# A change to a kernel

A Trainium2 kernel in raw Bass. Each change is traced through the code before it is run; then its result is given, and at the end why.

## The inputs

From the reference program:

~~~python
D_MODEL = 2048
BATCH = 1
SEQ = 256
DEPTH = 2
DEC_BATCH = 8
DEC_SEQ = 8
PAST_LEN = 2048
PAGE_SIZE = 128
M_HEADS = 8
M_DQK = D_MODEL // (2 * M_HEADS)
M_DV = D_MODEL // M_HEADS
M_CHUNK = 64
GATE_CAP = 15.0
H_DK = 128
H_HEADS = D_MODEL // H_DK
H_DV = D_MODEL // H_HEADS
H_FDIM = H_HEADS * H_DK
H_CHUNK = 32
FF_DIM = -(-8 * D_MODEL // (3 * 256)) * 256
N_MLSTM = (DEPTH + 1) // 2
N_HGRN = DEPTH // 2
M_IN = 2 * M_HEADS * M_DQK + 2 * M_HEADS * M_DV + 2 * M_HEADS
H_IN = 2 * H_FDIM + 2 * H_HEADS * H_DV
EPS = 1e-6
kernel_name = 'hybrid_mlstm_hgrn2_step'
_drawn_inputs = setup_inputs
def setup_inputs(seed: int = 0) -> dict:
    key = jax.random.key(seed)
    ks = jax.random.split(key, 24)
    nrm = jax.random.normal
    f32 = jnp.float32
    return {
        'x_prompt': nrm(ks[0], (BATCH, SEQ, D_MODEL), f32),
        'x_sample': nrm(ks[1], (DEC_BATCH, DEC_SEQ, D_MODEL), f32),
        'state_mlstm_C': 0.5 * nrm(ks[2], (N_MLSTM, DEC_BATCH, M_HEADS, M_DQK, M_DV), f32),
        'state_mlstm_n': jnp.abs(nrm(ks[3], (N_MLSTM, DEC_BATCH, M_HEADS, M_DQK), f32)),
        'state_mlstm_m': nrm(ks[4], (N_MLSTM, DEC_BATCH, M_HEADS), f32),
        'state_hgrn_S': 0.5 * nrm(ks[5], (N_HGRN, DEC_BATCH, H_HEADS, H_DK, H_DV), f32),
        'norm_mix_g': 1.0 + 0.02 * nrm(ks[6], (DEPTH, D_MODEL), f32),
        'norm_ffn_g': 1.0 + 0.02 * nrm(ks[7], (DEPTH, D_MODEL), f32),
        'norm_final_g': 1.0 + 0.02 * nrm(ks[8], (D_MODEL,), f32),
        'mlstm_w_in': nrm(ks[9], (N_MLSTM, D_MODEL, M_IN), f32) * D_MODEL ** -0.5,
        'mlstm_b_gates': jnp.concatenate([0.1 * nrm(ks[10], (N_MLSTM, M_HEADS), f32),
                                          3.0 + 3.0 * jax.random.uniform(ks[11], (N_MLSTM, M_HEADS), f32)], axis=-1),
        'mlstm_head_norm_g': 1.0 + 0.02 * nrm(ks[12], (N_MLSTM, M_HEADS * M_DV), f32),
        'mlstm_w_out': nrm(ks[13], (N_MLSTM, M_HEADS * M_DV, D_MODEL), f32) * (M_HEADS * M_DV) ** -0.5,
        'hgrn_w_in': nrm(ks[14], (N_HGRN, D_MODEL, H_IN), f32) * D_MODEL ** -0.5,
        'hgrn_lower_bounds': 0.1 * nrm(ks[15], (DEPTH, H_FDIM), f32),
        'hgrn_g_norm_g': 1.0 + 0.02 * nrm(ks[16], (N_HGRN, H_HEADS * H_DV), f32),
        'hgrn_w_out': nrm(ks[17], (N_HGRN, H_HEADS * H_DV, D_MODEL), f32) * (H_HEADS * H_DV) ** -0.5,
        'ffn_w_up': nrm(ks[18], (DEPTH, D_MODEL, 2 * FF_DIM), f32) * D_MODEL ** -0.5,
        'ffn_w_down': nrm(ks[19], (DEPTH, FF_DIM, D_MODEL), f32) * FF_DIM ** -0.5,
    }
def setup_inputs(seed=0):
    import zlib
    import numpy as np
    out = dict(_drawn_inputs(seed))
    spreads = {}
    factors = {'norm_final_g': 8.181,
     'mlstm_head_norm_g': 3.888,
     'hgrn_g_norm_g': 21.439,
     'norm_ffn_g': 2.93}
    for name, (base, spread) in spreads.items():
        noise = np.random.default_rng([zlib.crc32(name.encode()), seed]).standard_normal(out[name].shape)
        drawn = base * np.exp(spread * noise) if base else spread * noise
        out[name] = __import__('jax').numpy.asarray(drawn.astype(out[name].dtype))
    for name, factor in factors.items():
        out[name] = (out[name] * factor).astype(out[name].dtype)
    return out
~~~

## The kernel

This version passes the check below. Parts that the changes do not touch are left out, as marked.

~~~python
from contextlib import ExitStack
import concourse.bass as bass
from concourse import mybir
P = 128
D = 2048
KT = D // P
TP = 256
NB, TB = 8, 8
TS = NB * TB
T = TP + TS
ROW_GROUPS = 4
TW = T + TS
MH, MDV = 8, 256
# ... lines 14 to 20 left out
QK_SCALE = float(P) ** -0.5
# ... lines 22 to 36 left out
def plan(w_m_in, w_m_out, w_h_in, w_h_out, w_up, w_down):
    phases, raw = [], [0, 0, 0, 0]
    def add(name, iters, per, k, weights, row0, columns, ring=4, banks=2):
# ... lines 40 to 58 left out
def need(engine, semaphore, value):
    if not isinstance(value, int) or value > 0:
        engine.wait_ge(semaphore, value)
def trunk(nc, x_prompt, x_sample, C_in, n_in, m_in, S_in, norm_mix_g, norm_ffn_g, norm_final_g,
# ... lines 63 to 68 left out
    with ExitStack() as ctx:
# ... lines 70 to 72 left out
        def sem(name):
            return ctx.enter_context(nc.semaphore(name))
        x = sb("x", [P, KT, T])
        h_hi = sb("h_hi", [P, KT, T], F32R)
        h_lo = sb("h_lo", [P, KT, T], F32R)
        g_hi = sb("g_hi", [P, KT, T], F32R)
        g_lo = sb("g_lo", [P, KT, T], F32R)
        raw = sb("raw", [P, 4, KT * P])
        w_hi = sb("w_hi", [P, 2, KT * P], F32R)
        w_lo = sb("w_lo", [P, 2, KT * P], F32R)
        ident = sb("ident", [P, P])
        ones = sb("ones", [P, P])
# ... lines 85 to 91 left out
        gains = sb("gains", [P, 7 * KT])
# ... lines 93 to 105 left out
        arena = sb("arena", [P, ARENA])
# ... lines 107 to 134 left out
        rows_em, head_rows = g_lo[:, KT - 1, :], g_lo[:, KT - 2, 0:P]
        carve = Carve()
        x_tok = carve(3, D)
        vec_rows = carve(P, parts=7 * KT)
        bound_rows = carve(P, parts=2 * KT)
        n_rows = carve(P, parts=TS)
        wg_raw = carve(KT, 2 * MH)
# ... lines 142 to 150 stand in the diff
        rows8 = carve(NROWS, parts=MH)
        carve = Carve()
        kT, qT = carve(TW), carve(T)
        vT, oT = carve(2, TW), carve(2, T)
# ... lines 155 to 170 left out
        C = raw[:, 3, :].rearrange("p (b v) -> p b v", b=NB)
        carve = Carve()
# ... lines 173 to 186 left out
        S = carve(NB, P)
# ... lines 188 to 191 left out
        carve = Carve()
        fa, f_sig, f_full = carve(2, T), carve(2, T), carve(2, T)
        fu = carve(T)
        carve = Carve()
        y_tok = carve(3, D)
        y_T = carve(2, T)
        y_end = carve.at
# ... lines 199 to 204 stand in the diff
        hi_done, lo_done = sem("hi_done"), sem("lo_done")
        gemm_done, evac_done = sem("gemm_done"), sem("evac_done")
        X_PARTS = ((0, 4), (4, 10), (10, KT))
        x_landed = [sem(f"x_landed{i}") for i in range(len(X_PARTS))]
        gains_landed, vectors_landed, wg_landed = sem("gains_landed"), sem("vectors_landed"), sem("wg_landed")
        ones_ready, consts_ready, masks_ready = sem("ones_ready"), sem("consts_ready"), sem("masks_ready")
        x_turned, cols_turned, cols_kept = sem("x_turned"), sem("cols_turned"), sem("cols_kept")
        wg_zero, wg_hi_ready, wg_lo_ready = sem("wg_zero"), sem("wg_hi_ready"), sem("wg_lo_ready")
        lb_diff, lb_exp = sem("lb_diff"), sem("lb_exp")
# ... lines 214 to 219 stand in the diff
        m_row, m_turned, m_kept, m_expo, m_weights = sem("m_row"), sem("m_turned"), sem("m_kept"), sem("m_expo"), sem("m_weights")
        m_wk, m_vturned, m_vkept, m_qw = sem("m_wk"), sem("m_vturned"), sem("m_vkept"), sem("m_qw")
        m_scores, m_att, m_num, m_abs, m_hs = sem("m_scores"), sem("m_att"), sem("m_num"), sem("m_abs"), sem("m_hs")
        m_sq, m_sig, m_sum, m_rstd, m_gated = sem("m_sq"), sem("m_sig"), sem("m_sum"), sem("m_rstd"), sem("m_gated")
        m_old, m_old_kept, g_old, g_old_kept = sem("m_old"), sem("m_old_kept"), sem("g_old"), sem("g_old_kept")
        m_sums, m_sq_sum = sem("m_sums"), sem("m_sq_sum")
        m_new0, m_new1, m_vhalf = sem("m_new0"), sem("m_new1"), sem("m_vhalf")
        m_Cp, m_C0, m_C1 = sem("m_Cp"), sem("m_C0"), sem("m_C1")
        C_landed, C_stored = sem("C_landed"), sem("C_stored")
        n_turned, n_done, n_stored = sem("n_turned"), sem("n_done"), sem("n_stored")
        g_fsig, g_f, g_logf = sem("g_fsig"), sem("g_f"), sem("g_logf")
        g_sums, g_exps, g_factors = sem("g_sums"), sem("g_exps"), sem("g_factors")
        g_diff, g_pairexp = [sem(f"g_diff{i}") for i in range(3)], [sem(f"g_pairexp{i}") for i in range(3)]
        g_pair = [sem(f"g_pair{i}") for i in range(3)]
        g_p, g_c = [sem(f"g_products{i}") for i in range(3)], [sem(f"g_copied{i}") for i in range(3)]
        g_ikept, g_kkept, g_ihalf, g_o, g_sq, g_sum, g_rstd = (sem("g_" + n) for n in ("ikept", "kkept", "ihalf", "o", "sq", "sum", "rstd"))
        g_S, g_full, g_hi_done, g_gated = sem("g_S"), sem("g_full"), sem("g_hi_done"), sem("g_gated")
        S_landed, S_stored = sem("S_landed"), sem("S_stored")
        f_a, f_sig_done, f_hidden = sem("f_a"), sem("f_sig_done"), sem("f_hidden")
        y_gained, y_turned, y_kept = sem("y_gained"), sem("y_turned"), sem("y_kept")
        y_scaled_dve, y_scaled_act, y_stored = sem("y_scaled_dve"), sem("y_scaled_act"), sem("y_stored")
        def apart(engine):
            engine.sem_inc(passed, 1)
# ... lines 243 to 254 left out
        def split_high(act, ph, it, s):
            n = ph.base + it * ph.per + s
            act.wait_ge(raw_landed[s % ph.ring], ph.landed(it, s) * 16)
            need(act, gemm_done, n - 1)
            for half in range(2):
                part = half_of(ph, half)
                act.activation(w_hi[:, s % 2, part], raw[:, s % ph.ring, part], ACT.Copy).then_inc(hi_done, 1)
        def split_low(dve, ph, it, s):
            n = ph.base + it * ph.per + s
            for half in range(2):
                part = half_of(ph, half)
                dve.wait_ge(hi_done, 2 * n + half + 1)
                dve.tensor_tensor(w_lo[:, s % 2, part], raw[:, s % ph.ring, part],
                                  w_hi[:, s % 2, part].bitcast(F32), ALU.subtract).then_inc(lo_done, 1)
        def product_steps(pe, ph, s, ks, hi, lo, before_k=None):
            out = bank[s % ph.banks][:, 0:T]
            for k in ks:
                if before_k:
                    before_k(k)
                tile_hi = w_hi[:, s % 2, k * P:(k + 1) * P]
                tile_lo = w_lo[:, s % 2, k * P:(k + 1) * P]
                pe.matmul(out, tile_hi, hi[:, k, :], start=(k == 0), stop=False)
                pe.matmul(out, tile_hi, lo[:, k, :], start=False, stop=False)
                last = pe.matmul(out, tile_lo, hi[:, k, :], start=False, stop=(k == ph.k - 1))
            return last
        def products(pe, ph, it, s, hi, lo, before_k=None):
            n = ph.base + it * ph.per + s
            for half in range(2):
                pe.wait_ge(lo_done, 2 * n + half + 1)
                ks = range(half * ph.k // 2, (half + 1) * ph.k // 2)
                last = product_steps(pe, ph, s, ks, hi, lo, before_k)
            last.then_inc(gemm_done, 1)
        NORM_GAIN = (GAIN_MIX[0], GAIN_FFN[0], GAIN_MIX[1], GAIN_FFN[1], None)
        def x_tile_act(act, r, j, parity):
            act.wait_ge(x_done, r * KT + j + 1)
            apart(act)
            if NORM_GAIN[r] is not None:
                act.activation(h_hi[:, bass.ds(j, 1), :], x[:, bass.ds(j, 1), :], ACT.Copy,
                               scale=gains[:, bass.ds(NORM_GAIN[r] + j, 1)]).then_inc(x_hi_done, 1)
            need(act, sumsq_ready, r * KT + j - 1)
            apart(act)
            act.activation(square[:, parity, :], x[:, bass.ds(j, 1), :], ACT.Square).then_inc(x_sq_done, 1)
        def x_tile_dve(dve, r, j, parity, first):
            if NORM_GAIN[r] is not None:
                dve.wait_ge(x_hi_done, r * KT + j + 1)
                dve.scalar_tensor_tensor(h_lo[:, bass.ds(j, 1), :], x[:, bass.ds(j, 1), :],
                                         gains[:, bass.ds(NORM_GAIN[r] + j, 1)],
                                         h_hi[:, bass.ds(j, 1), :].bitcast(F32),
                                         ALU.mult, ALU.subtract).then_inc(x_lo_done, 1)
            dve.wait_ge(x_sq_done, r * KT + j + 1)
            if first:
                dve.tensor_scalar(sumsq, square[:, parity, :], 1.0, None, ALU.mult).then_inc(sumsq_ready, 1)
            else:
                dve.tensor_tensor(sumsq, sumsq, square[:, parity, :], ALU.add).then_inc(sumsq_ready, 1)
            dve.drain()
            if r == 4:
                need(dve, y_turned, j - 1)
                apart(dve)
                dve.tensor_scalar(y_T[:, parity:parity + 1, :], x[:, bass.ds(j, 1), :],
                                  gains[:, bass.ds(GAIN_FINAL + j, 1)], None, ALU.mult).then_inc(y_gained, 1)
        def norm_pe(pe, r):
            pe.wait_ge(sumsq_ready, (r + 1) * KT)
            pe.matmul(MX[5][:, 0:T], ones[:, :], sumsq, start=True, stop=True).then_inc(sum_done, 1)
        def norm_act(act, r, evacuated):
            act.preload_act_table_set(EXP_LN_SET)
            need(act, evac_done, evacuated)
            act.wait_ge(sum_done, r + 1)
            act.activation(rstd[:, :], MX[5][:, 0:T], ACT.Ln, scale=1.0 / D, bias=eps_col[:, :])
            act.drain()
            act.activation(rstd[:, :], rstd[:, :], ACT.Exp, scale=-0.5).then_inc(rstd_ready, 1)
        M_IN, M_OUT, H_IN, H_OUT = by_name["m_in"], by_name["m_out"], by_name["h_in"], by_name["h_out"]
# ... lines 326 to 334 left out
        def _(sp):
            for q, (j0, j1) in enumerate(X_PARTS):
                for b, (src, n) in enumerate(((x_prompt[0, 0:P, :], P), (x_prompt[0, P:TP, :], P),
# ... lines 338 to 344 stand in the diff
                        sp.wait_ge(C_stored, MH * 32)
                    load_tile(sp, ph, 0, s)
                if ph.iters > 1:
                    with sp.Fori(1, ph.iters) as it:
                        for s in range(ph.per):
                            load_tile(sp, ph, it, s)
            for part in range(2):
                c = slice(part * D // 2, (part + 1) * D // 2)
                for b, (dst, n) in enumerate(((y_prompt[0, 0:P, :], P), (y_prompt[0, P:TP, :], P),
                                              (y_sample.rearrange("a b d -> (a b) d"), TS))):
                    if b == 1:
                        sp.wait_ge(y_scaled_act, part + 1)
                    else:
                        sp.wait_ge(y_scaled_dve, 2 * part + (1 if b == 0 else 2))
                    sp.dma_start(dst[:, c], y_tok[0:n, b, c]).then_inc(y_stored, 16)
            sp.wait_ge(y_stored, 96)
        @block.gpsimd
        def _(pool):
            C_src, C_dst = C_in[0].rearrange("b h c v -> h c b v"), C_out[0].rearrange("b h c v -> h c b v")
# ... lines 364 to 402 left out
            pool.tensor_tensor(quarters[:, 0:4], quarters[:, 0:4], quarters[:, 4:8], ALU.add)
            pool.drain()
# ... lines 405 to 411 stand in the diff
            for v, n, l in levels:
                pool.memset(v, 1.0)
# ... lines 414 to 429 left out
            for j in range(1, ROW_GROUPS):
                pool.tensor_tensor(tree[:, :, 0:32], tree[:, :, 0:32], tree[:, :, 32 * j:32 * j + 32], ALU.add)
                pool.drain()
            for b in range(3):
                pool.tensor_copy(tree_mask[:, :, 32 * b:32 * b + 32], tree[:, :, 0:32])
            pool.drain()
# ... lines 436 to 441 stand in the diff
            pool.wait_ge(m_stored, 32)
            def store_C(h):
                pool.wait_ge(m_C1, h + 1)
                apart(pool)
                at = h
                pool.dma_start(C_dst[bass.ds(at, 1)], C).then_inc(C_stored, 16)
                pool.dma_start(C_prompt[0, 0, bass.ds(at, 1)], C_p).then_inc(C_stored, 16)
                pool.wait_ge(C_stored, 32 * (h + 1))
                apart(pool)
            with pool.Fori(0, MH - 1) as h:
                store_C(h)
                pool.dma_start(C, C_src[bass.ds(h + 1, 1)]).then_inc(C_landed, 16)
            store_C(MH - 1)
            pool.wait_ge(n_done, 1)
            pool.dma_start(n_out[0].rearrange("b h c -> (b h) c"), n_stage[0:TS, :]).then_inc(n_stored, 16)
            pool.dma_start(n_prompt[0, 0], n_stage[TS:TS + MH, :]).then_inc(n_stored, 16)
            pool.wait_ge(n_stored, 32)
            pool.wait_ge(evac_done, H_IN.base + 1)
            pool.dma_start(S, S_src[0]).then_inc(S_landed, 16)
            def store_S(h):
                pool.wait_ge(g_S, h + 1)
                apart(pool)
                at = h
                pool.dma_start(S_dst[bass.ds(at, 1)], S).then_inc(S_stored, 16)
                pool.dma_start(S_prompt[0, 0, bass.ds(at, 1)], S_p).then_inc(S_stored, 16)
# ... lines 467 to 469 left out
                store_S(h)
                pool.dma_start(S, S_src[bass.ds(h + 1, 1)]).then_inc(S_landed, 16)
# ... lines 472 to 477 stand in the diff
                           (5 * KT, mlstm_head_norm_g.rearrange("l (k p) -> (l k) p", p=P)),
                           (6 * KT, hgrn_g_norm_g.rearrange("l (k p) -> (l k) p", p=P))):
# ... lines 480 to 492 stand in the diff
                for p0 in (0, 32):
                    act.activation(t_gate[p0:p0 + MH], z_gate[p0:p0 + MH], ACT.Tanh, scale=1.0 / CAP,
# ... lines 495 to 497 left out
                act.activation(t_gate[32:32 + MH], t_gate[32:32 + MH], ACT.Exp, scale=-CAP)
                act.drain()
# ... lines 500 to 506 stand in the diff
                act.activation(rows8[:, R_DECAY:R_EM], rows8[:, R_DECAY:R_EM], ACT.Exp).then_inc(gates_exp, 1)
                act.drain()
                act.activation(rows_main[0:MH], rows8[:, 0:R_EM], ACT.Copy)
                act.activation(rows_em[0:MH], rows8[:, R_EM:], ACT.Copy).then_inc(rows_hi, 1)
            def m2(h):
                act.wait_ge(m_turned, h + 1)
                need(act, m_C1, h)
                act.activation(k_tok, MX[2][:, 0:3 * P].rearrange("p (a b) -> p a b", a=3), ACT.Copy)
                act.activation(em, MX[1][:, 0:T], ACT.Copy)
                act.preload_act_table_set(EXP_LN_SET)
                act.wait_ge(m_expo, h + 1)
                act.activation(spread[:, :], MX[0][:, T:T + NB + TS], ACT.Copy).then_inc(m_kept, 1)
                act.activation(att, att, ACT.Exp, scale=-1.0).then_inc(m_weights, 1)
            def m4(h):
                act.wait_ge(m_vturned, h + 1)
                for i in range(2):
                    last = act.activation(v_tok[:, :, i * P:(i + 1) * P],
                                          MX[2 + i][:, 0:3 * P].rearrange("p (a b) -> p a b", a=3), ACT.Copy)
                last.then_inc(m_vkept, 1)
            def m6(h):
                act.wait_ge(m_old, h + 1)
                act.activation(old_tok, MX[5][:, 0:MDV], ACT.Copy).then_inc(m_old_kept, 1)
                act.wait_ge(m_num, h + 1)
                act.activation(den, MX[1][:, 0:T], ACT.Abs).then_inc(m_abs, 1)
                act.wait_ge(evac_done, M_IN.base + 6 * h + 6)
                act.activation(oT, oT, ACT.Sigmoid).then_inc(m_sig, 1)
                act.wait_ge(m_hs, h + 1)
                act.activation(vT[:, :, 0:T], hs, ACT.Square).then_inc(m_sq, 1)
            def m7(h):
                act.preload_act_table_set(EXP_LN_SET)
                act.wait_ge(m_sum, h + 1)
                act.activation(m_rs, MX[1][:, 0:T], ACT.Ln, scale=1.0 / MDV, bias=eps_col[:, :])
                act.drain()
# ... lines 540 to 561 stand in the diff
                act.wait_ge(y_turned, j + 1)
                apart(act)
                tile = MX[parity]
                at = j * P if isinstance(j, int) else act.snap(j * P)
                act.activation(y_tok[:, 0:2, bass.ds(at, P)], tile[:, 0:TP].rearrange("p (b c) -> p b c", b=2), ACT.Copy)
                act.activation(y_tok[0:TS, 2:3, bass.ds(at, P)],
                               tile[0:TS, TP:TP + P].rearrange("p (b c) -> p b c", b=1), ACT.Copy).then_inc(y_kept, 1)
# ... lines 569 to 699 left out
            act.wait_ge(sum_done, 5)
# ... lines 701 to 703 left out
            for p0, cols in ((P, slice(0, 2)), (TS, slice(2, 3))):
                last = act.activation(rstd_cols[0:p0, cols], rstd_cols[0:p0, cols], ACT.Exp, scale=-0.5)
            last.then_inc(rstd_ready, 1)
            act.drain()
            for part in range(2):
                c = slice(part * D // 2, (part + 1) * D // 2)
# ... lines 710 to 733 stand in the diff
                dve.drain()
                for v, fill in ((sum_restart, 0.0), (max_restart, -FAR)):
                    dve.memset(v[0:MH, 0:1], fill)
                    dve.memset(v[0:MH, TP:T:TB], fill)
                dve.wait_ge(cols_turned, 2)
                dve.tensor_copy(bound_cols[:, 2:4, :], bank[3][:, 0:2 * KT].rearrange("p (l k) -> p l k", l=2))
                dve.tensor_copy(n_cols[:, :, :], bank[3][:, 2 * KT:2 * KT + TS].rearrange("p (b h) -> p b h", b=NB))
# ... lines 741 to 743 left out
                dve.wait_ge(rstd_ready, 1)
# ... lines 745 to 747 left out
                dve.drain()
                dve.tensor_tensor(bounds[:, 0, :], bound_cols[:, 2, :], bound_cols[:, 3, :], ALU.max)
                dve.drain()
# ... lines 751 to 756 stand in the diff
                dve.wait_ge(gates_capped, 1)
                dve.tensor_scalar(row_w[0:MH, 0:T], t_gate[32:32 + MH], -1.0, None, ALU.mult)
                dve.tensor_scalar(row_a[0:MH, 0:T], t_gate[0:MH], CAP, None, ALU.mult)
                dve.drain()
                dve.tensor_tensor_scan(row_b[0:MH], sum_restart[0:MH], row_w[0:MH, 0:T], 0.0, ALU.mult, ALU.add)
                dve.drain()
                dve.tensor_tensor(row_a[0:MH, 0:T], row_a[0:MH, 0:T], row_b[0:MH], ALU.subtract)
# ... lines 764 to 784 left out
                dve.tensor_tensor(rows8[:, R_INTER:R_EM].rearrange("p (b t) -> p b t", b=NB),
                                  m0[:, :].rearrange("p (b a) -> p b a", a=1).to_broadcast((MH, NB, TB)), M_seq,
                                  ALU.subtract).then_inc(gates_summed, 1)
            def lower_bounds():
# ... lines 789 to 801 left out
            def keep_gate_columns():
                dve.wait_ge(rows_turned, 1)
                turned = MX[1][:, 0:2 * 3 * MH].rearrange("p (w b h) -> p w b h", w=2, b=3)
                dve.tensor_copy(gate_cols[:, :, :, :], turned).then_inc(rows_kept, 1)
                dve.wait_ge(rows_hi, 1)
                for rows, cols in ((rows_main, slice(0, R_EM)), (rows_em, slice(R_EM, NROWS))):
                    last = dve.tensor_tensor(rows[32:32 + MH], rows8[:, cols], rows[0:MH].bitcast(F32), ALU.subtract)
                last.then_inc(rows_ready, 1)
                dve.drain()
                dve.memset(v_tok[:, 0:2, MDV:MDV + 1], 1.0)
                dve.memset(q_old, 0.0)
                dve.drain()
# ... lines 814 to 821 left out
            def m_evac(h, s):
                dve.wait_ge(gemm_done, M_IN.base + 6 * h + s + 1)
                if s < 3:
                    out, scale = ((kT, QK_SCALE), (vT[:, 0, :], None), (vT[:, 1, :], None))[s]
                    evac_twice(out, s % 2, scale).then_inc(evac_done, 1)
                else:
                    evac_scaled((qT, oT[:, 0, :], oT[:, 1, :])[s - 3], s % 2).then_inc(evac_done, 1)
            def head_col(v, h):
                return v[:, bass.ds(h, 1)]
            def m1(h):
                need(dve, m_turned, h)
                dve.tensor_scalar(head_rows, ones[:, :], head_of_row[:, bass.ds(h, 1)], None, ALU.mult).then_inc(m_row, 1)
            def m2(h):
                dve.wait_ge(m_turned, h + 1)
                for out, src, blk in ((slice(0, TP), slice(0, TP), 0), (slice(TP, TP + P), slice(P, TP), 1),
                                      (slice(TP + P, TP + P + TS), slice(TP, T), 2)):
                    last = dve.scalar_tensor_tensor(att[:, out], MX[0][:, src], gate_cols[:, 0, blk, bass.ds(h, 1)],
                                                    penal[:, out], ALU.subtract, ALU.max)
                last.then_inc(m_expo, 1)
                dve.wait_ge(m_kept, h + 1)
                for blk in range(3):
                    last = dve.tensor_scalar(wk[:, blk, :], k_tok[:, blk, :], gate_cols[:, 1, blk, bass.ds(h, 1)], None, ALU.mult)
                last.then_inc(m_wk, 1)
            def m4(h):
                dve.drain()
                dve.tensor_tensor(qw, qT[:, TP:T], spread[:, NB:], ALU.mult)
                dve.tensor_tensor(one_by_one(q_old), by_group(qT[:, TP:T]), by_group(spread[:, NB:]), ALU.mult)
                dve.drain()
                dve.tensor_tensor(qn.rearrange("p (b t) -> p b t", b=NB), qw.rearrange("p (b t) -> p b t", b=NB),
                                  n_cols[:, :, bass.ds(h, 1)].to_broadcast((P, NB, TB)), ALU.mult).then_inc(m_qw, 1)
            def m5(h):
                dve.wait_ge(m_scores, h + 1)
                dve.wait_ge(m_weights, h + 1)
                dve.tensor_tensor(att, att, MX[0][:, 0:TP + P + TS], ALU.mult).then_inc(m_att, 1)
                dve.drain()
                dve.tensor_tensor(att_sums[:, 0:P], att[:, P:TP], att[:, TP:TP + P], ALU.add)
                dve.tensor_tensor(att_sums[:, P:], att[:, TP + P:], qn, ALU.add).then_inc(m_sums, 1)
                dve.wait_ge(m_vkept, h + 1)
                for u in range(2):
                    last = dve.tensor_scalar(v_half[:, u * MDV:(u + 1) * MDV], v_tok[:, 2, 0:MDV], half_mask[:, u:u + 1], None, ALU.mult)
                last.then_inc(m_vhalf, 1)
# ... lines 863 to 868 left out
            def m6(h):
# ... lines 870 to 884 left out
                dve.tensor_tensor(n_new[:, 0:NB * MH].rearrange("p (b h) -> p b h", b=NB)[:, :, bass.ds(h, 1)],
                                  n_kept.rearrange("p (b a) -> p b a", a=1),
                                  MX[4][:, MDV + 8:MDV + 8 + NB].rearrange("p (b a) -> p b a", a=1), ALU.add).then_inc(m_Cp, 1)
                dve.wait_ge(m_sq, h + 1)
                dve.tensor_tensor(vT[:, 0, 0:T], vT[:, 0, 0:T], vT[:, 1, 0:T], ALU.add).then_inc(m_sq_sum, 1)
            def m7(h):
# ... lines 891 to 901 left out
                for i in range(2):
                    last = dve.tensor_tensor(g_lo[:, bass.ds(h * 2 + i, 1), :], oT[:, i:i + 1, :],
                                             g_hi[:, bass.ds(h * 2 + i, 1), :].bitcast(F32), ALU.subtract)
# ... lines 905 to 908 left out
            def m8(h):
                new_C(2)
# ... lines 911 to 936 stand in the diff
                j = it * 4 + s
                dve.wait_ge(gemm_done, ph.base + j + 1)
                add = dve.tensor_tensor(x[:, bass.ds(j, 1), :], x[:, bass.ds(j, 1), :],
                                        bank[s % ph.banks][:, 0:T].rearrange("p (a t) -> p a t", a=1), ALU.add)
                add.then_inc(evac_done, 1)
                if r is not None:
                    dve.wait_ge(evac_done, ph.base + j + 1)
                    dve.sem_inc(x_done, 1)
# ... lines 945 to 960 left out
            def ffn(layer, r_in, previous):
                for g, (first, n) in enumerate(GROUPS):
                    up, down = by_name[f"up{layer}{g}"], by_name[f"down{layer}{g}"]
                    pairs = layer * (FF // P) + first
                    def evac(it, s):
                        u, pair = s // 2, it * 2 + s // 2
                        dve.wait_ge(gemm_done, up.base + it * 4 + s + 1)
                        if s % 2 == 0:
                            evac_scaled(fa[:, u, :], s).then_inc(evac_done, 1)
                            dve.wait_ge(evac_done, up.base + it * 4 + s + 1)
                            dve.sem_inc(f_a, 1)
                            return
                        evac_scaled(fu, s).then_inc(evac_done, 1)
# ... lines 974 to 1007 left out
            def h_evac(h, s):
# ... lines 1009 to 1011 left out
                else:
                    out, scale = ((hf, None), (hg, None), (hq, QK_SCALE))[s]
# ... lines 1014 to 1138 left out
            def h_body(it, one_back, two_back):
                for s in range(4):
                    split_low(dve, H_IN, it, s)
                    if s:
                        h_evac_late = s - 1
                        if not (s == 3 and one_back is not None):
                            if s == 1 and one_back is None:
                                dve.wait_ge(rstd_ready, 3)
# ... lines 1147 to 1176 left out
            dve.wait_ge(rstd_ready, 5)
            for part in range(2):
                c = slice(part * D // 2, (part + 1) * D // 2)
                for b, n in ((0, P), (2, TS)):
                    dve.tensor_scalar(y_tok[0:n, b, c], y_tok[0:n, b, c], rstd_cols[0:n, b:b + 1], None,
                                      ALU.mult).then_inc(y_scaled_dve, 1)
# ... lines 1183 to 1197 stand in the diff
                    pe.transpose(bank[2][:, 0:7 * KT], vec_rows, ident[0:7 * KT, 0:7 * KT]).then_inc(cols_turned, 1)
                k = j - behind
                if k < 0:
                    continue
                if k == 0:
# ... lines 1203 to 1214 stand in the diff
            def rows_to_columns():
                pe.wait_ge(gates_exp, 1)
                for which, row in ((0, row_a), (1, row_w)):
                    for b in range(3):
                        src = row[0:MH, b * P:(b + 1) * P]
                        last = pe.transpose(MX[1][:, which * 3 * MH + b * MH:which * 3 * MH + (b + 1) * MH],
                                            src, ident[0:MH, 0:MH])
                last.then_inc(rows_turned, 1)
# ... lines 1223 to 1227 left out
            def m1(h):
                pe.wait_ge(m_row, h + 1)
                need(pe, m_rstd, h)
                need(pe, m_C0, h)
                pe.wait_ge(rows_ready, 1)
                pe.matmul(MX[0][:, 0:R_EM], head_rows, rows_main, start=True, stop=True)
                pe.matmul(MX[1][:, 0:T], head_rows, rows_em, start=True, stop=True)
                pe.wait_ge(evac_done, M_IN.base + 6 * h + 1)
                turn(2, kT).then_inc(m_turned, 1)
            def m3(h):
                pe.wait_ge(m_kept, h + 1)
                need(pe, m_C1, h)
                pe.wait_ge(evac_done, M_IN.base + 6 * h + 3)
                turn(2, vT[:, 0, :])
                turn(3, vT[:, 1, :]).then_inc(m_vturned, 1)
            def m4(h):
                pe.wait_ge(m_expo, h + 1)
                pe.wait_ge(evac_done, M_IN.base + 6 * h + 4)
                pe.matmul(MX[0][:, 0:TP], kT[:, 0:P], qT[:, 0:TP], start=True, stop=True)
                pe.matmul(MX[0][:, TP:TP + P], kT[:, P:TP], qT[:, P:TP], start=True, stop=True)
                pe.matmul(MX[0][:, TP + P:TP + P + TS], kT[:, TP:TW], qT[:, TP:T], start=True, stop=True).then_inc(m_scores, 1)
# ... lines 1249 to 1257 left out
            def old_states(h, k):
                if k == 6:
                    pe.wait_ge(m_qw, h + 1)
                    pe.wait_ge(C_landed, 16 * (h + 1))
                    for u in range(2):
                        for g in range(ROW_GROUPS):
                            last = pe.matmul(MX[5][group(g), 0:MDV], old_queries(q_old, g, u), C[:, 2 * g + u, :],
                                             start=(u == 0), stop=(u == 1), skip_group_check=True)
                    last.then_inc(m_old, 1)
            def m5(h):
# ... lines 1268 to 1282 left out
            def m6(h):
                pe.wait_ge(m_sq_sum, h + 1)
                pe.matmul(MX[1][:, 0:T], ones[:, :], vT[:, 0, 0:T], start=True, stop=True).then_inc(m_sum, 1)
                pe.wait_ge(m_vhalf, h + 1)
                need(pe, m_C1, h)
# ... lines 1288 to 1303 stand in the diff
                pe.wait_ge(y_gained, j + 1)
                need(pe, y_kept, j - 1)
                for b, n in enumerate((P, P, TS)):
                    last = pe.transpose(MX[parity][0:n, b * P:(b + 1) * P], y_T[:, parity, b * P:b * P + n], ident[:, :])
# ... lines 1308 to 1317 left out
            def ffn(layer, r_in):
                for g, (first, n) in enumerate(GROUPS):
                    up, down = by_name[f"up{layer}{g}"], by_name[f"down{layer}{g}"]
                    def x_ready(k):
                        pe.wait_ge(x_lo_done, r_in * KT + k + 1)
# ... lines 1323 to 1336 left out
            pe.transpose(MX[0][0:(NB + 1) * MH, 0:P], n_new[:, :], ident[:, :]).then_inc(n_turned, 1)
# ... lines 1338 to 1431 left out
            def last_heads(tile, k):
                at = (tile, k)
# ... lines 1434 to 1482 left out
~~~

## The check

Each version is built for the chip and then run in the instruction-level simulator with its race detector on. The run must end, and the outputs must be finite and agree with the reference within bounds. A version can fail by a data race, a semaphore race, a deadlock, NaN or inf, wrong values, a read of memory that it has not written, or a refusal by the build. The simulator fills memory that was never written with NaN and refuses most reads of bytes that still belong to an earlier tile. The race detector takes semaphore waits and drains, with what follows from them, as order. Queue order serves between TensorE's matmuls and transposes, except in the row-tile case below; on another engine it does not order a compute instruction's write after an earlier compute instruction's read, whatever the distance. It also counts as data races, when nothing orders them, two engines on one PSUM bank and 32-partition quadrant, reads included; two matmuls from different row tiles of one tiling mode into one bank and quadrant; and two Pool instructions in which different Q7 cores both read or both write the same 16 partitions, the cores being counted from each operand's start partition. A wait on an engine's compute instruction covers its earlier compute instructions. Most reads of SBUF or PSUM bytes last written under another tensor's name are refused, padding included.

## Change 1, to the kernel above

~~~diff
--- before.py
+++ after.py
@@ -142,9 +142,12 @@
         sumsq = carve(T)
         square = carve(2, T)
         bound_cols = carve(4, KT)
+        sq_cols, sq_sums = carve(6), carve(3)
+        sq_diag = square.rearrange("p a t -> p (a t)")[:, 0:TP + TS]
         tree = carve(len(LEVELS), P)
         assert carve.at <= ARENA - (TP + P + TS)
         carve = Carve()
+        carve.at = 2 * TW + 2 * TW + 2 * T
         z_gate, t_gate, row_b = carve(T), carve(T), carve(T)
         row_a, row_w = carve(TW), carve(TW)
         sum_restart, max_restart = carve(T), carve(T)
@@ -199,6 +202,13 @@
         assert y_end <= ARENA - (TP + P + TS)
         bank = [ctx.enter_context(nc.psum_tensor(f"bank{i}", [P, 512], F32)) for i in range(8)]
         MX = bank[2:8]
+        TURNED = bank[4:7]
+        SQUARES_AT = (5, 6, 7, 8, 10, 11)
+        TILE_0_AT = {11: (0, 3), 12: (3, 6), 13: (6, 9), 14: (9, 12), 15: (12, 14), 16: (14, 15), 17: (15, 16)}
+        WARM_UP = 12
+        squares_out = [v[:, half * D // 2:(half + 1) * D // 2] for v in (raw[:, 3, :], g_hi[:, 7:14, :].rearrange("p a t -> p (a t)"),
+                                                                        g_lo[:, 7:14, :].rearrange("p a t -> p (a t)")) for half in range(2)]
+        gw_hi, gw_lo = (v[:, 0:7, :].rearrange("p a t -> p (a t)")[:, 0:KT * P] for v in (g_hi, g_lo))
         NEW_C, NEW_S = (0, 2, 3, 5), (0, 1, 2, 3)
         raw_landed = [sem(f"raw_landed{i}") for i in range(4)]
         passed = sem("passed")
@@ -214,6 +224,7 @@
         gates_done = sem("gates_done")
         rows_hi, rows_ready = sem("rows_hi"), sem("rows_ready")
         gates_scaled, gates_capped, gates_summed, gates_exp = sem("gates_scaled"), sem("gates_capped"), sem("gates_summed"), sem("gates_exp")
+        sq_cols_ready, sq_diag_ready = sem("sq_cols_ready"), sem("sq_diag_ready")
         rows_turned, rows_kept, m_stored = sem("rows_turned"), sem("rows_kept"), sem("m_stored")
         x_done, x_hi_done, x_sq_done, x_lo_done = sem("x_done"), sem("x_hi_done"), sem("x_sq_done"), sem("x_lo_done")
         sumsq_ready, sum_done, rstd_ready = sem("sumsq_ready"), sem("sum_done"), sem("rstd_ready")
@@ -338,7 +349,6 @@
                                               (x_sample.rearrange("a b d -> (a b) d"), TS))):
                     part = slice(j0 * P, j1 * P)
                     sp.dma_start(x_tok[0:n, b, part], src[:, part]).then_inc(x_landed[q], 16)
-            sp.dma_start(wg_raw, mlstm_w_in[0].rearrange("(k p) m -> p k m", p=P)[:, :, 3 * D:3 * D + 2 * MH]).then_inc(wg_landed, 16)
             for ph in phases:
                 for s in range(ph.per):
                     if ph is M_OUT and s == 3:
@@ -405,7 +415,6 @@
             pool.tensor_tensor(half_mask[:, :], quarters[:, 0:2], quarters[:, 2:4], ALU.add)
             pool.memset(restart[:, 0:TP:SEG], 0.0)
             pool.memset(restart[:, TP:T:TB], 0.0).then_inc(consts_ready, 1)
-            pool.dma_start(C, C_src[0]).then_inc(C_landed, 16)
             levels = [(tree[:, i, :].rearrange("p (n h r) -> p n h r", h=2, r=l)[:, :, 1, :], P // (2 * l), l)
                       for i, l in enumerate(LEVELS[1:])]
             diag = tree[:, len(LEVELS) - 1, :]
@@ -436,6 +445,8 @@
             sample = tree_mask[:, :, 2 * 32:]
             pool.affine_select(out=sample, in_=sample, pattern=[[0, len(LEVELS)], [0, 32]], compare_op=ALU.is_ge,
                                fill=0.0, base=TS - 1, channel_multiplier=-1).then_inc(masks_ready, 1)
+            pool.wait_ge(sq_cols_ready, 1)
+            pool.dma_start(C, C_src[0]).then_inc(C_landed, 16)
             pool.wait_ge(gates_summed, 1)
             pool.dma_start(m_prompt[0].rearrange("a h -> h a"), row_m[0:MH, TP - 1:TP]).then_inc(m_stored, 16)
             pool.dma_start(m_out[0].rearrange("b h -> h b"), row_m[0:MH, TP + TB - 1:T:TB]).then_inc(m_stored, 16)
@@ -472,6 +483,7 @@
             store_S(HH - 1)
         @block.scalar
         def _(act):
+            act.dma_start(wg_raw, mlstm_w_in[0].rearrange("(k p) m -> p k m", p=P)[:, :, 3 * D:3 * D + 2 * MH]).then_inc(wg_landed, 16)
             for row, v in ((0, norm_mix_g.rearrange("l (k p) -> (l k) p", p=P)),
                            (2 * KT, norm_ffn_g.rearrange("l (k p) -> (l k) p", p=P)),
                            (4 * KT, norm_final_g.rearrange("(k p) -> k p", p=P)),
@@ -480,13 +492,27 @@
                 act.dma_start(vec_rows[row:row + v.shape[0], :], v).then_inc(gains_landed, 16)
             act.wait_ge(cols_kept, 1)
             for j in range(KT):
-                x_tile_act(act, 0, j, j % 2)
+                act.wait_ge(x_turned, j + 1)
+                act.activation(h_hi[:, j, :], TURNED[j % 3][:, 0:T], ACT.Copy, scale=gains[:, j:j + 1]).then_inc(x_hi_done, 1)
                 if j == 0:
                     act.wait_ge(wg_landed, 16)
                     act.wait_ge(wg_zero, 2)
-                    wide = w_hi[:, 1, :].rearrange("p (k m) -> p k m", k=KT)
+                    wide = gw_hi.rearrange("p (k m) -> p k m", k=KT)
                     act.activation(wide[:, :, 0:MH], wg_raw[:, :, 0:MH], ACT.Copy)
                     act.activation(wide[:, :, 32:32 + MH], wg_raw[:, :, MH:], ACT.Copy).then_inc(wg_hi_ready, 1)
+                if j in SQUARES_AT:
+                    b, half = divmod(SQUARES_AT.index(j), 2)
+                    n = (P, P, TS)[b]
+                    for q in range(len(X_PARTS)):
+                        act.wait_ge(x_landed[q], 48)
+                    last = act.activation(squares_out[SQUARES_AT.index(j)][0:n], x_tok[0:n, b, half * D // 2:(half + 1) * D // 2],
+                                          ACT.Square, accum_out=sq_cols[0:n, 2 * b + half:2 * b + half + 1])
+                    if j == SQUARES_AT[-1]:
+                        last.then_inc(sq_cols_ready, 1)
+                if j == 9:
+                    split_high(act, M_IN, 0, 0)
+            act.sem_inc(x_sq_done, KT)
+            split_high(act, M_IN, 0, 1)
             act.wait_ge(consts_ready, 1)
             def gate_rows():
                 act.wait_ge(gates_scaled, 1)
@@ -500,7 +526,7 @@
                 act.activation(t_gate[32:32 + MH], t_gate[32:32 + MH], ACT.Ln, bias=ones[32:32 + MH, 0:1]).then_inc(gates_capped, 1)
                 act.wait_ge(lb_diff, 1)
                 act.activation(bound_cols[:, 0:2, :], bound_cols[:, 0:2, :], ACT.Exp).then_inc(lb_exp, 1)
-                split_high(act, M_IN, 0, 2)
+                split_high(act, M_IN, 0, 3)
                 act.wait_ge(gates_summed, 1)
                 act.activation(rows8[:, R_EM:R_EM + T], row_m[0:MH], ACT.Exp, scale=-1.0)
                 act.activation(row_w[0:MH], row_w[0:MH], ACT.Exp)
@@ -540,22 +566,22 @@
                 act.activation(m_rs, m_rs, ACT.Exp, scale=-0.5).then_inc(m_rstd, 1)
             def m_body(it, before):
                 for s in range(6):
-                    if not (s in (1, 2) and isinstance(it, int)):
-                        split_high(act, M_IN, it, s)
-                    if s == 0 and isinstance(it, int):
-                        act.wait_ge(gates_done, 1)
-                        split_high(act, M_IN, it, 1)
-                        norm_act(act, 0, 0)
-                        gate_rows()
-                    if s == 0 and before is not None:
+                    split_high(act, M_IN, it, s)
+                    if s == 0:
                         m6(before)
-                    if s == 1 and before is not None:
+                    if s == 1:
                         m7(before)
                     if s == 2:
                         m2(it)
                     if s == 4:
                         m4(it)
-            m_body(0, None)
+            norm_act(act, 0, 0)
+            split_high(act, M_IN, 0, 2)
+            gate_rows()
+            split_high(act, M_IN, 0, 4)
+            m2(0)
+            split_high(act, M_IN, 0, 5)
+            m4(0)
             with act.Fori(1, MH) as it:
                 m_body(it, it - 1)
             def keep_y(j, parity):
@@ -710,24 +736,35 @@
                 act.activation(y_tok[:, 1, c], y_tok[:, 1, c], ACT.Copy, scale=rstd_cols[:, 1:2]).then_inc(y_scaled_act, 1)
         @block.vector
         def _(dve):
-            dve.memset(w_hi[:, 1, :].bitcast(F32), 0.0).then_inc(wg_zero, 1)
-            dve.memset(w_lo[:, 1, :].bitcast(F32), 0.0).then_inc(wg_zero, 1)
+            dve.memset(gw_hi.bitcast(F32), 0.0).then_inc(wg_zero, 1)
+            dve.memset(gw_lo.bitcast(F32), 0.0).then_inc(wg_zero, 1)
+            dve.memset(sq_cols, 0.0)
             dve.wait_ge(cols_turned, 1)
             dve.tensor_copy(gains[:, :], bank[2][:, 0:7 * KT]).then_inc(cols_kept, 1)
             dve.drain()
-            for j in range(KT + 1):
-                if j < KT:
-                    dve.wait_ge(x_turned, j + 1)
-                    dve.tensor_copy(x[:, j, :], bank[j % 2][:, 0:T]).then_inc(x_done, 1)
-                if j > 0:
-                    x_tile_dve(dve, 0, j - 1, (j - 1) % 2, j == 1)
-                if j == 1:
+            for j in range(KT):
+                dve.wait_ge(x_hi_done, j + 1)
+                dve.scalar_tensor_tensor(h_lo[:, j, :], TURNED[j % 3][:, 0:T], gains[:, j:j + 1], h_hi[:, j, :].bitcast(F32),
+                                         ALU.mult, ALU.subtract).then_inc(x_lo_done, 1)
+                dve.tensor_copy(x[:, j, :], TURNED[j % 3][:, 0:T]).then_inc(x_done, 1)
+                if j == 0:
                     dve.wait_ge(wg_hi_ready, 1)
-                    lo_wide = w_lo[:, 1, :].rearrange("p (k m) -> p k m", k=KT)
-                    hi_wide = w_hi[:, 1, :].rearrange("p (k m) -> p k m", k=KT).bitcast(F32)
+                    lo_wide = gw_lo.rearrange("p (k m) -> p k m", k=KT)
+                    hi_wide = gw_hi.rearrange("p (k m) -> p k m", k=KT).bitcast(F32)
                     dve.tensor_tensor(lo_wide[:, :, 0:MH], wg_raw[:, :, 0:MH], hi_wide[:, :, 0:MH], ALU.subtract)
                     dve.tensor_tensor(lo_wide[:, :, 32:32 + MH], wg_raw[:, :, MH:], hi_wide[:, :, 32:32 + MH],
                                       ALU.subtract).then_inc(wg_lo_ready, 1)
+                if j == 10:
+                    split_low(dve, M_IN, 0, 0)
+                if j == 13:
+                    dve.wait_ge(sq_cols_ready, 1)
+                    dve.tensor_tensor(sq_sums, sq_cols[:, 0:6:2], sq_cols[:, 1:6:2], ALU.add)
+                    dve.drain()
+                    for b, n in enumerate((P, P, TS)):
+                        last = dve.tensor_scalar(sq_diag[:, b * P:b * P + n], ident[:, 0:n], sq_sums[:, b:b + 1], None, ALU.mult)
+                    last.then_inc(sq_diag_ready, 1)
+            dve.sem_inc(sumsq_ready, KT)
+            split_low(dve, M_IN, 0, 1)
             def gate_rows():
                 dve.memset(sum_restart[0:MH], 1.0)
                 dve.memset(max_restart[0:MH], 0.0)
@@ -751,6 +788,7 @@
                 for l in range(2):
                     last = dve.tensor_tensor(bound_cols[:, l, :], bound_cols[:, 2 + l, :], bounds[:, 0, :], ALU.subtract)
                 last.then_inc(lb_diff, 1)
+                split_low(dve, M_IN, 0, 2)
                 dve.memset(rows_main.bitcast(F32), 0.0)
                 dve.memset(rows_em.bitcast(F32), 0.0)
                 dve.tensor_tensor(head_of_row[:, :], ident[:, 0:MH], ident[:, 32:32 + MH], ALU.add)
@@ -911,26 +949,34 @@
                 new_C(3).then_inc(m_C1, 1)
             def m_body(it, before):
                 for s in range(6):
-                    if not (s in (1, 2) and isinstance(it, int)):
-                        split_low(dve, M_IN, it, s)
-                    if s == 0 and isinstance(it, int):
-                        split_low(dve, M_IN, it, 1)
-                        gate_rows()
-                        split_low(dve, M_IN, 0, 2)
-                        lower_bounds()
-                        keep_gate_columns()
-                    if s == 0 and before is not None:
+                    split_low(dve, M_IN, it, s)
+                    if s == 0:
                         m_evac(before, 5)
                         m6(before)
-                    if s == 1 and before is not None:
+                    if s == 1:
                         m7(before)
-                    if s == 2 and before is not None:
+                    if s == 2:
                         m8(before)
                     if s:
                         m_evac(it, s - 1)
                     if s in (1, 2, 4, 5):
                         {1: m1, 2: m2, 4: m4, 5: m5}[s](it)
-            m_body(0, None)
+            dve.wait_ge(rstd_ready, 1)
+            m_evac(0, 0)
+            gate_rows()
+            m_evac(0, 1)
+            split_low(dve, M_IN, 0, 3)
+            lower_bounds()
+            keep_gate_columns()
+            m1(0)
+            m_evac(0, 2)
+            split_low(dve, M_IN, 0, 4)
+            m_evac(0, 3)
+            m2(0)
+            split_low(dve, M_IN, 0, 5)
+            m_evac(0, 4)
+            m4(0)
+            m5(0)
             with dve.Fori(1, MH) as it:
                 m_body(it, it - 1)
             def x_evac(ph, r, it, s):
@@ -1183,15 +1229,17 @@
         @block.tensor
         def _(pe):
             pe.wait_ge(ones_ready, 1)
-            behind = 3
+            for _ in range(WARM_UP):
+                pe.matmul(bank[1][:, 0:P], ones[:, :], ones[:, :], start=True, stop=True)
+            behind = 2
             for j in range(KT + behind):
                 if j < KT:
                     for q, (j0, j1) in enumerate(X_PARTS):
                         if j == j0:
                             pe.wait_ge(x_landed[q], 48)
-                    need(pe, x_done, j - 1)
+                    need(pe, x_done, j - 2)
                     for b, n in enumerate((P, P, TS)):
-                        last = pe.transpose(bank[j % 2][:, b * P:b * P + n], x_tok[0:n, b, j * P:(j + 1) * P], ident[0:n, 0:n])
+                        last = pe.transpose(TURNED[j % 3][:, b * P:b * P + n], x_tok[0:n, b, j * P:(j + 1) * P], ident[0:n, 0:n])
                     last.then_inc(x_turned, 1)
                 if j == 0:
                     pe.wait_ge(gains_landed, 80)
@@ -1203,12 +1251,24 @@
                     pe.wait_ge(wg_lo_ready, 1)
                     pe.wait_ge(cols_kept, 1)
                 pe.wait_ge(x_lo_done, k + 1)
-                hi, lo = w_hi[:, 1, k * P:(k + 1) * P], w_lo[:, 1, k * P:(k + 1) * P]
+                hi, lo = gw_hi[:, k * P:(k + 1) * P], gw_lo[:, k * P:(k + 1) * P]
                 pe.matmul(MX[0][:, 0:T], hi, h_hi[:, k, :], start=(k == 0), stop=False)
                 pe.matmul(MX[0][:, 0:T], hi, h_lo[:, k, :], start=False, stop=False)
                 last = pe.matmul(MX[0][:, 0:T], lo, h_hi[:, k, :], start=False, stop=(k == KT - 1))
-            last.then_inc(gates_done, 1)
-            norm_pe(pe, 0)
+                if k == KT - 1:
+                    last.then_inc(gates_done, 1)
+                if j == 16:
+                    pe.wait_ge(sq_diag_ready, 1)
+                    for b, n in enumerate((P, P, TS)):
+                        last = pe.matmul(MX[5][:, b * P:b * P + n], ones[:, :], sq_diag[:, b * P:b * P + n], start=True, stop=True)
+                    last.then_inc(sum_done, 1)
+                if j in TILE_0_AT:
+                    k0_, k1_ = TILE_0_AT[j]
+                    for k in range(k0_, k1_):
+                        if k % (KT // 2) == 0:
+                            pe.wait_ge(lo_done, 2 * k // KT + 1)
+                        last = product_steps(pe, M_IN, 0, (k,), h_hi, h_lo)
+            last.then_inc(gemm_done, 1)
             pe.wait_ge(vectors_landed, 80)
             pe.transpose(bank[3][:, 0:2 * KT], bound_rows, ident[0:2 * KT, 0:2 * KT])
             pe.transpose(bank[3][:, 2 * KT:2 * KT + TS], n_rows, ident[0:TS, 0:TS]).then_inc(cols_turned, 1)
@@ -1288,16 +1348,22 @@
                 new_C().then_inc(m_new1, 1)
             def m_body(it, before):
                 for s in range(6):
-                    if s == 2 and isinstance(it, int):
-                        pe.wait_ge(evac_done, 1)
                     products(pe, M_IN, it, s, h_hi, h_lo, (lambda k: old_states(it, k)) if s == 5 else None)
-                    if s == 1 and isinstance(it, int):
-                        rows_to_columns()
-                    if s == 0 and before is not None:
+                    if s == 0:
                         m6(before)
                     if s in (1, 3, 4, 5):
                         {1: m1, 3: m3, 4: m4, 5: m5}[s](it)
-            m_body(0, None)
+            products(pe, M_IN, 0, 1, h_hi, h_lo)
+            pe.wait_ge(evac_done, 1)
+            products(pe, M_IN, 0, 2, h_hi, h_lo)
+            products(pe, M_IN, 0, 3, h_hi, h_lo)
+            rows_to_columns()
+            m1(0)
+            products(pe, M_IN, 0, 4, h_hi, h_lo)
+            m3(0)
+            m4(0)
+            products(pe, M_IN, 0, 5, h_hi, h_lo, lambda k: old_states(0, k))
+            m5(0)
             with pe.Fori(1, MH) as it:
                 m_body(it, it - 1)
             def turn_y(j, parity):
~~~

### Trace

1. Hunks in order.
 - Arena: `sq_cols` (6 words), `sq_sums` (3), `sq_diag` over `square`. Gate rows start at word 2176.
 - Names: `TURNED` = banks 4, 5, 6; `squares_out` in raw slot 3 and tiles 7:14 of g_hi and g_lo; `gw_hi`, `gw_lo` in tiles 0:7.
 - Two semaphores: `sq_cols_ready`, `sq_diag_ready`.
 - SP loses the `wg_raw` load and ACT gains it. Pool's first C load moves behind `sq_cols_ready`.
 - ACT: h_hi comes straight from PSUM, with six accumulating Squares, split_high 0 and 1 early, and head 0 unrolled.
 - DVE: h_lo and x from `TURNED`, the diagonal, early splits, head 0 unrolled.
 - PE: warm-up into bank 1, `behind` 2, row sums into bank 7, tile 0 inside the loop, head 0 unrolled.

2. Arena. T=320, TW=384. The first carve is x_tok 0:6144, vec_rows to 6272, bound_rows 6400, n_rows 6528, wg_raw 6784, sumsq 7104, square 7744, bound_cols 7808, new columns 7817, then tree. Growth is 9 words (36 bytes). ARENA and LEVELS are left out, so the assert cannot be summed. The gate carve runs z_gate 2176, t_gate 2496, row_b 2816, row_a 3136, row_w 3520, restarts 3904 to 4544, then rows8. With R_EM = 320+8+64 = 392 from the `spread` copy, NROWS = 712 and rows8 ends at 5256. That is inside x_tok and below bound_rows, which PE still transposes afterwards.

3. Why 2176: kT 0:384, qT 704, vT 1472, oT 2112. Does `m_evac(0, 0)` or `m_evac(0, 1)` now hit live gate rows? They write 0:384 and 704:1088. Neither overlaps. Does kT overwrite an x_tok still being read? PE's transposes precede the `gemm_done` increment, and ACT's Squares precede `sq_cols_ready`, awaited at DVE j=13. Both readers are covered.

4. Later head buffers may lie over 2176:5256 (left out). In `keep_gate_columns`, the v_tok and q_old memsets follow `rows_turned` (PE's reads of row_a, row_w), `rows_hi` (ACT's reads) and `dve.drain()` (DVE's own). `row_m`, read by Pool's m stores, is not in the printed gate carve and its definition is left out; nothing printed places it in the moved range.

5. PSUM ring. PE at tile j needs `x_done` >= j-2, so at j=3 it needs 1: DVE's x copy of tile 0, hence its h_lo read too, and ACT's read behind `x_hi_done`. At j=15 it needs 13, tile 12, same bank. ACT and DVE on one bank: DVE waits `x_hi_done, j + 1` first, so their reads are ordered. Bank 2 holds gains, then gates, separated by `cols_kept`.

6. Is the gate weight complete? DVE zeros gw_hi and gw_lo, ACT waits `wg_zero` 2 and writes wide, DVE writes the low part after `wg_hi_ready`, past a drain. The slice is 7*320 = 2240 >= 2048 words. PE waits `wg_lo_ready` at k=0 (j=2). The ACT DMA is plain, with the full 16 awaited.

7. Squares. ACT j=5,6,7,8,10,11 give (b, half) = (0,0),(0,1),(1,0),(1,1),(2,0),(2,1), all 1024 wide, each after 48 on every x_landed. Columns are 2b+half, and `sq_cols[:, 0:6:2] + sq_cols[:, 1:6:2]` pairs them correctly. For b=2 only 64 partitions are written. Are the other 64 NaN? No: `dve.memset(sq_cols, 0.0)` precedes `cols_kept`, which ACT waits on. The diagonal for b=2 multiplies ident[:,0:64] by zeros there, and ones.T @ diag gives each token's row sum on all partitions. Columns 0:128, 128:256, 256:320 are disjoint and each is a single start/stop matmul, so clearing the bank's bits harms nothing.

8. Does the C load race the discarded squares in raw slot 3? Pool waits `sq_cols_ready`, set by the last Square, which covers the earlier ones. Would SP load M_IN into slot 3? The ring value is left out, but C already occupies that slot in the passing layout and only M_OUT s=3 is shown waiting for C_stored; a ring of 3 fits. First use of C is behind `C_landed`.

9. Tile 0. Ranges cover k=0..15 once. At j=11 k is 0..2, `lo_done` 1; at j=13 k=8 waits `lo_done` 2. Highest k against the awaited `x_lo_done` (j-1 tiles): j=14 uses 11 with 13 tiles, j=15 uses 13 with 14, j=16 uses 14 with 15, j=17 uses 15 with 16. The inner loop reuses `k`, but the gates test and matmuls come first. Bank 0 accumulates apart from banks 2, 4 to 7. The final `last` at j=17 is tile 0's k=15, so `gemm_done` is right.

10. Cycle check in the loop. PE j=11 needs DVE's split_low after j=10, which needs ACT's split_high at j=9, which needs only raw_landed[0]; need(gemm_done, -1) vanishes. PE j=16 needs DVE j=13, which needs ACT j=11. No arrow returns.

11. `act.wait_ge(gates_done, 1)` is gone and `sum_done` now fires at j=16, before the last gate matmul at j=17. So can DVE read bank 2 too early after `rstd_ready`? `m_evac(0, 0)` comes before `gate_rows()` and waits `gemm_done` 1, issued after the gate matmuls on PE. The Trainium skill's TensorE page says matmuls complete in program order. Closed.

12. Unrolled head. split_high order is 0,1,2,3,4,5 and split_low the same, so 2n+half+1 counts hold. ACT split_high(2) needs gemm 1, (3) 2, (4) 3, (5) 4. PE products 1 needs lo 4, from DVE right after its loop; products 2 needs lo 6, inside gate_rows; products 3 needs lo 8, before lower_bounds; rows_to_columns then needs `gates_exp`, from ACT after split_high(3) and `gates_summed`. DVE waits `rows_turned` only in keep_gate_columns, after split_low(3). PE m1 needs `m_row`, from DVE m1. DVE then gives lo 10, m2, lo 12. PE products 4 runs on lo 10; m3 needs `m_kept` and evac 3; m4 needs evac 4; products 5 at k=6 needs `m_qw`, from DVE m4 after gemm 5. No cycle.

13. Product bank reuse: bank 0 for tile 2 waits evac_done 1. Bank 1 for tile 3 has split_low(3) after `m_evac(0, 1)`; tile 4 after `m_evac(0, 2)`; tile 5 after `m_evac(0, 3)`; the loop's tile 0 after `m_evac(0, 4)`. Each is carried by `lo_done`. The warm-up in bank 1 is PE only, and product 1 starts with start=True.

14. Skipped counts: `act.sem_inc(x_sq_done, KT)` and `dve.sem_inc(sumsq_ready, KT)` restore 16 for r=1. A sequencer increment does not by itself, with no covering wait or drain before it, prove completion, but the r=0 consumers are gone, and r=1's `x_sq_done` waits are for 17 or more from the same engine. ACT's need of 15 at r=1, j=0 guards no unread r=0 data: sq_diag's readers finished before `sum_done`, long behind. sum_done gets one increment, so later r+1 values hold.

15. Engine legality: each DVE instruction has one PSUM input. ACT's PSUM read and the fp32 accumulator column in SBUF break no stated rule. Tiles 14 and 15 of g_lo, holding head_rows and rows_em, are outside 7:14. The g_hi scratch is overwritten only much later, after `sq_cols_ready`.

16. Weighing. The riskiest new access is the gate read after the removed gates_done wait, closed by `dve.wait_ge(gemm_done, ...)` in `m_evac(0, 0)`. Next is the gate-row move, closed by the rows_turned and rows_hi waits for all printed names. The remaining doubt sits in left-out aliases and ARENA. The forecast is a pass.

Verdict before the run: it passes the check (chance of passing: 77 in 100).

### Result

The version failed with a data race.

~~~text
RaceCondition: Single-core race (core 0)
READ(arena) without proper synchronization with prior op WRITE(arena) which is Activation instruction #59, but this READ is only synchronized with Activation instructions through #58.
Prior Instruction I-1367 : ACT Activation wait:S[m_vturned]>=1 out=[dt.float32@arena_set+2496:[[9200, 128], [257, 3], [1, 128]]] in=[dt.float32@bank4_set:[[512, 128], [1, 384]], 0, 1, 0] func=ActivationFunctionType.Copy 
Current Instruction I-6847 :  PE Matmult wait:S[m_att]>=1 out=[dt.float32@bank4_set:[[512, 128], [1, 256]]] in=[dt.float32@arena_set+4163:[[9200, 128], [1, 256]], dt.float32@arena_set+2496:[[9200, 128], [1, 128]]] start_tensor_calc=True stop_tensor_calc=True tile_size=(128, 128) tile_position=(0, 0) 
~~~

## Trying a fix

A PE matmul that waits `m_att` >= 1 reads arena 2496. ACT #59, the copy of bank4 into `v_tok` in ACT's `m4(0)`, wrote it; PE is ordered only through #58. In the loop, `m4(it)` precedes `split_high` of tile 5, so PE's products of tile 5 inherit the copies through `hi_done` and `lo_done`. The change's unrolled head runs `split_high(act, M_IN, 0, 5)` before `m4(0)`, which cuts that chain. `m_att` cannot replace it: DVE's `m5` raises it before its own `m_vkept` wait. A repair must order both `v_tok` copies before PE's `m5(0)`, for the operand and for bank 4, which the matmul overwrites. PE waiting `m_vkept` there does so and keeps the early split; swapping ACT's lines would undo it. The loop needs nothing.

~~~diff
--- before.py
+++ after.py
@@ -1364,4 +1364,5 @@
             m4(0)
             products(pe, M_IN, 0, 5, h_hi, h_lo, lambda k: old_states(0, k))
+            pe.wait_ge(m_vkept, 1)
             m5(0)
             with pe.Fori(1, MH) as it:
~~~

`m_vkept` reaches 1 on the second copy, whose wait covers the first, so both the `v_tok` read and the overwrite of bank 4 become ordered. No cycle arises: ACT's `m4(0)` needs only `m_vturned`, which PE raises in `m3(0)`, earlier in its own order. No count changes. The remaining risk is a second fault hidden behind this one, in the left-out head buffers over the moved gate rows or in later reuse of the scratch areas. Chance of passing: 80 in 100.

The patched version passed the check.

The run confirms that the added wait closes the race and that no second fault hid behind it in this check; the patched version was not run on a chip. The patch cures the fault: it asks only for the `v_tok` copies that `m5(0)` needs, and ACT's early `split_high` of tile 5 stays. No other printed place needs mending, since the loop keeps the old order. No hunk was tested alone.

## Why change 1 failed

The deciding rule is the check's: semaphore waits and drains, with what follows from them, are the order, and a wait on an engine's compute instruction covers, of that engine's compute instructions, only that one and its earlier ones. Before the change ACT's queue put `m4(0)` ahead of the split that PE's tile 5 waits for. The Trainium skill's architecture page likewise says that engines synchronize only through semaphores, so a chip has the hazard too: stale `v_tok` or a collision on the bank. Whether tile 5's matmuls usually hide it was not run.

The trace in hindsight. Step 12 went wrong. It listed "split_high order is 0,1,2,3,4,5" and concluded "No cycle", but tested the unrolled head only for deadlock and semaphore counts. It never set ACT's old order (4, m4, 5) beside the new `split_high(act, M_IN, 0, 5)` followed by `m4(0)`, and so assumed that an order free of cycles also keeps every data dependence. `v_tok` appears only in step 4, for the memsets, and never for the copies that PE consumes.

The printed code gave the warning: `m_vkept` is raised by ACT's `m4`, yet none of PE's printed lines waits on it. The body of PE's `m5` is left out; that it reads `v_tok` behind no such wait is shown by the message. Step 16 ranked the removal of the gates_done wait as riskiest, though that one closes, and left the real gap unnamed; its forecast of a pass was false.

To carry over. When a change moves a producer past a step whose semaphore its consumers wait on, as `m4(0)` past `split_high(act, M_IN, 0, 5)`, list what that semaphore covered by queue order and find for each lost item a wait, or a chain of waits, that still orders it; add a wait only where none is left.
